# A change to a kernel

A Trainium2 kernel in Tile for eight cores. Each change is traced through the code before it is run; then its result is given, and at the end why.

## The inputs

From the reference program:

~~~python
D_MODEL = 1024
BATCH = 1
SEQ = 512
DEPTH = 1
MIX_WIDTH = D_MODEL
HEAD_DIM = 64
A_WIDTH = D_MODEL // 4
B_WIDTH = D_MODEL // 2
C_WIDTH = D_MODEL // 4
A_HEADS = A_WIDTH // HEAD_DIM
B_HEADS = B_WIDTH // HEAD_DIM
C_GROUPS = C_WIDTH // HEAD_DIM
IN_COLS = 2 * A_WIDTH + 3 * B_WIDTH + 2 * C_WIDTH
CHUNK = 128
MOBA_BLOCK = 256
MOBA_TOPK = 3
Q_BLK = 64
CONV_WIDTH = 31
MEM_LEN = 256
X_HEADS = 4
X_HEAD_DIM = D_MODEL // X_HEADS
D_FF = 4 * D_MODEL
EPS = 1e-6
kernel_name = "hymba_style_gmlp_moba_conformer_hybrid"
_drawn_inputs = setup_float32
def setup_float32(seed: int = 0) -> dict:
    key = jax.random.key(0)
    ks = jax.random.split(key, 24)
    f32 = jnp.float32
    L = DEPTH
    def nrm(k, shape, scale):
        return jax.random.normal(k, shape, f32) * scale
    def gain(k, shape):
        return 1.0 + 0.05 * jax.random.normal(k, shape, f32)
    return {
        "x": nrm(ks[0], (BATCH, SEQ, D_MODEL), 1.0),
        "mem": nrm(ks[1], (BATCH, MEM_LEN, D_MODEL), 1.0),
        "pre_mix_g": gain(ks[2], (L, D_MODEL)),
        "w_in": nrm(ks[3], (L, D_MODEL, IN_COLS), D_MODEL ** -0.5),
        "gate_ln_g": gain(ks[4], (L, A_WIDTH)),
        "gate_ln_b": nrm(ks[5], (L, A_WIDTH), 0.02),
        "w_s": nrm(ks[6], (L, A_HEADS, CHUNK, CHUNK), CHUNK ** -0.5),
        "b_s": nrm(ks[7], (L, A_HEADS, CHUNK), 0.02),
        "w_dw": nrm(ks[8], (L, CONV_WIDTH, C_WIDTH), CONV_WIDTH ** -0.5),
        "b_dw": nrm(ks[9], (L, C_WIDTH), 0.02),
        "conv_gn_g": gain(ks[10], (L, C_WIDTH)),
        "conv_gn_b": nrm(ks[11], (L, C_WIDTH), 0.02),
        "w_out": nrm(ks[12], (L, MIX_WIDTH, D_MODEL), MIX_WIDTH ** -0.5),
        "post_mix_g": gain(ks[13], (L, D_MODEL)),
        "pre_x_g": gain(ks[14], (L, D_MODEL)),
        "mem_g": gain(ks[15], (L, D_MODEL)),
        "w_xq": nrm(ks[16], (L, D_MODEL, D_MODEL), D_MODEL ** -0.5),
        "w_xkv": nrm(ks[17], (L, D_MODEL, 2 * D_MODEL), D_MODEL ** -0.5),
        "w_xo": nrm(ks[18], (L, D_MODEL, D_MODEL), D_MODEL ** -0.5),
        "post_x_g": gain(ks[19], (L, D_MODEL)),
        "pre_ffn_g": gain(ks[20], (L, D_MODEL)),
        "w_ff1": nrm(ks[21], (L, D_MODEL, D_FF), D_MODEL ** -0.5),
        "w_ff2": nrm(ks[22], (L, D_FF, D_MODEL), D_FF ** -0.5),
        "post_ffn_g": gain(ks[23], (L, D_MODEL)),
    }
def setup_float32(seed=0):
    import zlib
    import numpy as np
    out = dict(_drawn_inputs(seed))
    spreads = {}
    factors = {'gate_ln_g': 3.277, 'gate_ln_b': 6.839, 'b_s': 5.301, 'b_dw': 2.715, 'conv_gn_b': 5.599}
    for name, (base, spread) in spreads.items():
        noise = np.random.default_rng([zlib.crc32(name.encode()), seed]).standard_normal(out[name].shape)
        drawn = base * np.exp(spread * noise) if base else spread * noise
        out[name] = __import__('jax').numpy.asarray(drawn.astype(out[name].dtype))
    for name, factor in factors.items():
        out[name] = (out[name] * factor).astype(out[name].dtype)
    return out
def setup_inputs():
    return {k: jnp.asarray(v).astype(jnp.bfloat16) for k, v in setup_float32(0).items()}
~~~

## The kernel

This version passes the check below. Parts that the changes do not touch are left out, as marked.

~~~python
import numpy as np
import ml_dtypes
from concourse import bass, mybir
AXES = ("core_a", "core_b", "hbm")
G8 = [list(range(8))]
NEG = -1.0e30
EPS = 1e-6
def input_shard_spec():
    return {
        "w_ff1": (None, None, AXES),
        "w_ff2": (None, AXES, None),
    }
def _consts():
    bf = ml_dtypes.bfloat16
    i = np.arange(128)
    eye = np.eye(128)
    mask_q = np.where(i[None, :] <= i[:, None], 0.0, NEG)
    mask_k = np.where(i[:, None] <= i[None, :], 0.0, NEG)
    ones = np.ones((128, 128))
    blk64 = (i[:, None] // 64 == i[None, :] // 64) / 64.0
    blk8 = (i[:, None] // 8 == i[None, :] // 8) / 1024.0
    tril = (i[:, None] <= i[None, :]).astype(np.float64)
# ... lines 23 to 28 left out
    for m in range(3):
        sele[32 + m, 16 + m] = 1.0
    cen = np.eye(64) - 1.0 / 64
    ca = np.concatenate([eye, ones], axis=1).astype(bf)
    cb = np.concatenate([mask_q, mask_k, blk64, blk8, tril, sel], axis=1).astype(bf)
    kaug = np.zeros((8, 2, 512))
    perm = np.zeros((8, 128, 128))
    t = np.arange(512)
    for h in range(8):
# ... lines 38 to 41 left out
        for m in range(64):
            src = m if par == 0 else (m + 32) % 64
            perm[h, [src, 64 + src], 64 + m] = 1.0
            perm[h, [src, 64 + src], 0:64] = cen[m]
    return ca, cb, kaug.astype(bf), perm.astype(bf), sele[:, 0:32].astype(bf)
def kernel(tc, ins, outs):
    nc = tc.nc
    bf = mybir.dt.bfloat16
    f32 = mybir.dt.float32
    AL = mybir.AluOpType
    AF = mybir.ActivationFunctionType
    ET = mybir.EngineType
    X = mybir.AxisListType.X
    V, S, T, P, Y = nc.vector, nc.scalar, nc.tensor, nc.gpsimd, nc.sync
    ds = bass.ds
    ca_np, cb_np, kaug_np, perm_np, sele_np = _consts()
    c_ca = nc.inline_tensor(ca_np, name="c_ca")
# ... lines 59 to 64 left out
    def gate(later, earlier):
        tc.add_manual_dep(later.ins, earlier.ins.name,
                          mybir.DependencyInfo(mybir.DependencyClass.Sync, mybir.DependencyReason.DATA), reason="load order")
    with tc.sbuf_pool(name="sb", bufs=1) as sb, tc.sbuf_pool(name="wk", bufs=2) as wk, \
            tc.psum_pool(name="ps", bufs=1) as ps:
        def t(shape, dt, name):
            return sb.tile(shape, dt, name=name)
        def bank(name, shape=None):
            return ps.tile(shape or [128, 512], f32, tag="p", bufs=7, name=name)
        bsa = t([128, 8, 24], f32, "bsa")
        yall = t([128, 8, 64], bf, "yall")
        mT = t([128, 256, 8], bf, "mT")
        kv = t([128, 8, 512], bf, "kv")
# ... lines 78 to 82 left out
        with tc.manual_schedule(engines={ET.PE, ET.Activation, ET.DVE, ET.SP, ET.Pool}), \
                tc.collective(replica_groups=G8, shared_outs=[b[:] for b in landing], sems=len(landing)) as cc:
            def exchange(dst, dst_ap, src_ap, **kw):
                j = next(n for n, b in enumerate(landing) if b is dst)
                inc = cc.remote_dma_broadcast_einops(dst_ap, src_ap, remote_sem=cc.sems[j], **kw)
                cc.wait_inc(cc.sems[j], inc, acquire=[dst[:]])
            ca = t([128, 2, 128], bf, "ca")
            eye, ones = ca[:, 0, :], ca[:, 1, :]
            xt = [t([128, 1024], bf, f"x{i}") for i in range(4)]
            vecs = t([128, 128], bf, "vecs")
            cvec = t([128, 128], bf, "cvec")
# ... lines 94 to 106 left out
            for i in (1, 3):
                S.dma_start(out=xt[i][:], in_=x_d[128 * i:128 * i + 128, :])
            S.preload_act_table_set("natural_log_exp_and_others")
            vec0 = t([8, 128], bf, "vec0")
            Y.dma_start(out=xt[0][:], in_=x_d[0:128, :])
            Y.dma_start(out=vec0[:], in_=ins["pre_mix_g"][0].rearrange("(k p) -> k p", p=128))
            Y.dma_start(out=xt[2][:], in_=x_d[256:384, :])
            pid = nc.sync.partition_id()
            grp = pid // 2
            wva = t([128, 8, 128], bf, "wva")
            Y.dma_start(out=wva[:, :, 0:64], in_=w_in[:, :, ds(pid * 64 + 1536, 64)])
            Y.dma_start(out=wva[:, :, 64:96], in_=w_in[:, :, ds(pid * 32 + 256, 32)])
            Y.dma_start(out=wva[:, :, 96:128], in_=w_in[:, :, ds(pid * 32, 32)])
            wag = t([128, 8, 128], bf, "wag")
            Y.dma_start(out=wag[:, :, 0:64], in_=w_in[:, :, ds(grp * 64 + 2048, 64)])
            Y.dma_start(out=wag[:, :, 64:128], in_=w_in[:, :, ds(grp * 64 + 2304, 64)])
            memo = t([32, 1024], bf, "memo")
            Y.dma_start(out=memo[:], in_=ins["mem"][0][ds(pid * 32, 32), :])
            wqk = t([128, 8, 128], bf, "wqk")
            Y.dma_start(out=wqk[:, :, 0:64], in_=w_in[:, :, ds(pid * 64 + 512, 64)])
            Y.dma_start(out=wqk[:, :, 64:128], in_=w_in[:, :, ds(pid * 64 + 1024, 64)])
            cb = t([128, 6, 128], bf, "cb")
            mask_q, mask_k, blk64, blk8, tril, sel = [cb[:, j, :] for j in range(6)]
            sele = t([128, 32], bf, "sele")
            Y.dma_start(out=cb[:].rearrange("p a b -> p (a b)"), in_=c_cb[:, :])
            qT = t([66, 512], bf, "qT")
            kT = t([66, 512], bf, "kT")
            V.memset(qT[64:66, :], 1.0)
            Y.dma_start(out=kT[64:66, :], in_=c_kaug[ds(pid, 1), :, :].rearrange("a p t -> (a p) t"))
            wkv = t([128, 8, 256], bf, "wkv")
            w_xkv = ins["w_xkv"][0].rearrange("(k p) c -> p k c", p=128)
            Y.dma_start(out=wkv[:, :, 0:128], in_=w_xkv[:, :, ds(pid * 128, 128)])
            Y.dma_start(out=wkv[:, :, 128:256], in_=w_xkv[:, :, ds(pid * 128 + 1024, 128)])
            bs = t([1, 128], bf, "bs")
            Y.dma_start(out=bs[:], in_=ins["b_s"][0][ds(grp, 1), :])
            lng = t([128, 32], bf, "lng")
            lnb = t([128, 32], bf, "lnb")
            Y.dma_start(out=lng[:], in_=ins["gate_ln_g"][0:1, ds(pid * 32, 32)].broadcast_to([128, 32]))
            Y.dma_start(out=lnb[:], in_=ins["gate_ln_b"][0:1, ds(pid * 32, 32)].broadcast_to([128, 32]))
            gmr = t([32, 1024], bf, "gmr")
            Y.dma_start(out=gmr[:], in_=ins["mem_g"][0:1, :].broadcast_to([32, 1024]))
            memg = t([32, 1024], bf, "memg")
            xown = t([64, 1024], bf, "xown")
            Y.dma_start(out=xown[:], in_=x_d[ds(pid * 64, 64), :])
            qid = P.partition_id()
            qgrp = qid // 2
            perm = t([128, 128], bf, "perm")
            P.dma_start(out=cvec[0:31, 0:64], in_=ins["w_dw"][0][:, ds(qgrp * 64, 64)])
            P.dma_start(out=cvec[0:30, 64:128], in_=ins["w_dw"][0][1:31, ds(qgrp * 64, 64)])
            for n, name in enumerate(["b_dw", "conv_gn_g", "conv_gn_b"]):
                P.dma_start(out=cvec[32 + n:33 + n, 0:64], in_=ins[name][0:1, ds(qgrp * 64, 64)])
            P.dma_start(out=perm[:], in_=c_perm[ds(qid, 1), :, :].rearrange("a p t -> (a p) t"))
            P.dma_start(out=sele[:], in_=c_sele[:, :])
            ws = t([128, 128], bf, "ws")
            P.dma_start(out=ws[:], in_=ins["w_s"][0][ds(qgrp, 1), :, :].rearrange("a p t -> (a p) t"))
            wms = [ps.tile([128, 512], f32, tag="w", bufs=1, name="wm")]
            def heat(n):
                for _ in range(n):
                    T.matmul(wms[-1][:], lhsT=warm[:, 0:128], rhs=warm[:], start=True, stop=True)
            heat(8)
            hT = t([128, 8, 512], bf, "hT")
            ss = [t([128, 2], f32, f"ss{i}") for i in range(2)]
            dgr = [t([128, 128], bf, f"dgr{i}") for i in range(4)]
            gmix = t([128, 8], f32, "gmix")
            gp0 = bank("gp0", [128, 8])
            T.matmul(gp0[:], lhsT=vec0[:], rhs=eye[0:8, 0:8], start=True, stop=True)
            heat(3)
            def x_stat(i):
                junk = wk.tile([128, 1024], bf, name="junk")
                acc = ss[i // 2][:, i % 2:i % 2 + 1]
                if i % 2 == 0:
                    V.scalar_tensor_tensor(junk[:], xt[i][:], 2.0 ** -10, xt[i][:], op0=AL.mult, op1=AL.mult, accum_out=acc)
                else:
                    S.activation(junk[:], xt[i][:], AF.Square, scale=1.0 / 32, accum_out=acc)
            def x_rstd(j):
                S.activation(ss[j][:], ss[j][:], AF.Ln, bias=EPS)
                S.activation(ss[j][:], ss[j][:], AF.Exp, scale=-0.5)
                for i in range(2):
                    V.tensor_scalar(dgr[2 * j + i][:], eye, ss[j][:, i:i + 1], None, op0=AL.mult)
            tr = {}
            def x_tr(i):
                pa, pb = bank("tr0"), bank("tr1")
                for k in range(8):
                    T.matmul((pa if k < 4 else pb)[:, 128 * (k % 4):128 * (k % 4) + 128], lhsT=xt[i][:, 128 * k:128 * k + 128],
                             rhs=dgr[i][:], start=(k % 4 == 0), stop=(k % 4 == 3), skip_group_check=True)
                tr[i] = pa, pb
            def x_out(i, h, by, ks=range(4)):
                c = slice(128 * i, 128 * i + 128)
                p = tr[i][h]
                if by is S:
                    for k in ks:
                        S.activation(hT[:, 4 * h + k, c], p[:, 128 * k:128 * k + 128], AF.Copy, scale=gmix[:, 4 * h + k:4 * h + k + 1])
                elif by is P:
                    S.activation(hT[:, 4 * h:4 * h + 4, c], p[:].rearrange("p (k t) -> p k t", k=4), AF.Copy)
# ... lines 201 to 207 left out
            def va_mm(i):
                if not vab:
                    vab.append(bank("va"))
                for k in range(8):
                    T.matmul(vab[0][:, 128 * i:128 * i + 128], lhsT=hT[:, k, 128 * i:128 * i + 128], rhs=wva[:, k, :],
                             start=(i == 0 and k == 0), stop=(i == 3 and k == 7), skip_group_check=True)
            ag = []
            th = t([64, 2, 256], f32, "th")
            def ag_mm(h):
                ag.append(bank("ag", [128, 256]))
                for k in range(8):
                    T.matmul(ag[h][:], lhsT=wag[:, k, :], rhs=hT[:, k, 256 * h:256 * h + 256], start=(k == 0), stop=(k == 7))
            def gated(h):
                c = 256 * h
                V.scalar_tensor_tensor(y2[0:64, 32 + c:288 + c], th[:, h, :], 1.0, ag[h][0:64, :], op0=AL.add, op1=AL.mult)
                V.tensor_copy(y2[64:128, 31 + c:287 + c], y2[0:64, 32 + c:288 + c])
# ... lines 224 to 229 left out
            x_tr(0)
            heat(1)
            x_tr(1)
            x_out(0, 1, P)
            x_out(0, 0, V)
            x_rstd(1)
            x_out(1, 1, P)
            heat(2)
            x_out(1, 0, V)
            x_tr(2)
# ... lines 240 to 265 left out
            mjunk = wk.tile([128, 1024], bf, name="junk")
            S.activation(mjunk[0:32, :], memo[:], AF.Square, scale=1.0 / 32, accum_out=mss[:])
            vu = t([128, 4, 64], bf, "vu")
            S.activation(vu[:], va3[:, :, 64:128], AF.Gelu)
            S.activation(vaug[:, :, 0:64], va3[:, :, 0:64], AF.Copy)
            S.preload_act_table_set("natural_log_exp_and_others")
            bst = t([128, 4, 6], f32, "bst")
            for i in range(4):
                last_bn = V.bn_stats(bst[:, i, :], vu[:, i, 0:32])
            exchange(bsa, bsa[:], bst[:].rearrange("p a b -> p (a b)"), repeat="R p f -> S p R f")
            P.tensor_tensor(memg[:], memo[:], gmr[:], op=AL.mult)
            for n, name in enumerate(["pre_mix_g", "post_mix_g", "pre_x_g", "mem_g", "post_x_g", "pre_ffn_g", "post_ffn_g"]):
                P.dma_start(out=vecs[8 * n:8 * n + 8, :], in_=ins[name][0].rearrange("(k p) -> k p", p=128))
            wo = t([128, 8, 1024], bf, "wo")
            w_out = ins["w_out"][0]
            wob = w_out[256:768, :].rearrange("(r p) c -> p r c", p=64)
            woa = w_out[0:256, :].rearrange("(r p) c -> p r c", p=32)
            woc = w_out[768:1024, :].rearrange("(r p) c -> p r c", p=32)
            def load_wo(h):
                rr = slice(4 * h, 4 * h + 4)
                return [Y.dma_start(out=dst, in_=src)
                        for dst, src in ((wo[0:64, rr], wob[:, rr]), (wo[64:96, rr], woa[:, rr]), (wo[96:128, rr], woc[:, rr]))]
            load_wo(0)
            gate(Y.dma_start(out=wo[0:64, 4:8], in_=wob[:, 4:8]), last_bn)
            wxq = t([128, 8, 1024], bf, "wxq")
            w_xq = ins["w_xq"][0].rearrange("(k p) c -> p k c", p=128)
            qp = []
            def qk_mm(h):
                qp.append([bank("qp", [128, 256]) for j in range(2)])
                for k in range(8):
                    for j in range(2):
                        T.matmul(qp[h][j][64 * j:64 * j + 64, :], lhsT=wqk[:, k, 64 * j:64 * j + 64], rhs=hT[:, k, 256 * h:256 * h + 256],
                                 start=(k == 0), stop=(k == 7), tile_position=(0, 64 * j))
            def qk_out(h):
                c = slice(256 * h, 256 * h + 256)
                V.tensor_copy(kT[0:64, c], qp[h][1][64:128, :])
                if h == 0:
                    V.tensor_copy(qT[0:64, c], qp[h][0][0:64, :])
                else:
                    S.activation(qT[0:64, c], qp[h][0][0:64, :], AF.Copy)
            yT = t([128, 512], bf, "yT")
            att = {}
            def att_s(i):
                c = slice(128 * i, 128 * i + 128)
                n = 128 * (i + 1)
                sp = bank("sp")
                T.matmul(sp[:, 0:n], lhsT=qT[:, c], rhs=kT[:, 0:n], start=True, stop=False, skip_group_check=True)
                T.matmul(sp[:, c], lhsT=eye, rhs=mask_q, start=False, stop=True, skip_group_check=True)
                mx = t([128, 1], f32, f"mx{i}")
                V.reduce_max(mx[:], sp[:, 0:n], axis=X)
                dg = t([128, 128], bf, f"dg{i}")
                V.tensor_scalar(dg[:], eye, mx[:], -1.0, op0=AL.mult, op1=AL.mult)
                att[i] = dg
            def att_t(i):
                c = slice(128 * i, 128 * i + 128)
                n = 128 * (i + 1)
                dg = att[i]
                tp = bank("tp")
                for j in range(i + 1):
                    T.matmul(tp[:, 128 * j:128 * j + 128], lhsT=kT[:, 128 * j:128 * j + 128], rhs=qT[:, c], start=(j == 0), stop=False,
                             skip_group_check=True)
                T.matmul(tp[:, c], lhsT=eye, rhs=mask_k, start=False, stop=False, skip_group_check=True)
                T.matmul(tp[:, 0:n].rearrange("p (j q) -> p j q", q=128), lhsT=ones, rhs=dg[:].unsqueeze(1).broadcast_to([128, i + 1, 128]),
                         start=False, stop=True, skip_group_check=True)
                pT = t([128, 512], bf, f"pT{i}")
                S.activation(pT[:, 0:n], tp[:, 0:n], AF.Exp, scale=0.125)
                att[i] = pT
            def att_v(i, out, first, last):
                pT = att[i]
                for j in range(i + 1):
                    T.matmul(out, lhsT=vaug[:, j, :], rhs=pT[:, 128 * j:128 * j + 128], start=(first and j == 0), stop=(last and j == i),
                             skip_group_check=True)
            cv = ps.tile([128, 256], f32, tag="w", bufs=1, name="cv")
            def conv(lo, hi):
                for m in range(lo, hi):
                    for hf in range(2):
                        T.matmul(cv[64 * hf:64 * hf + 64, :] if m < 16 else cv[64 * hf:64 * hf + 64, :].rearrange("p (a t) -> p a t", a=2),
                                 lhsT=cw[:, m, :], start=(m == 0), stop=(m == 16), tile_position=(0, 64 * hf),
                                 rhs=y2[:, 256 * hf + 2 * m + 2:256 * hf + 2 * m + 258] if m < 16 else
                                 ones.unsqueeze(1).broadcast_to([128, 2, 128]))
            qk_mm(0)
# ... lines 347 to 349 left out
            for hf in range(2):
                T.matmul(small[64 * hf:64 * hf + 64, 0:2], lhsT=perm[:, 64:128], rhs=wcb[:], start=True, stop=True,
                         tile_position=(0, 64 * hf), skip_group_check=True)
            gnc = t([128, 2], f32, "gnc")
            V.tensor_copy(gnc[:], small[:, 0:2])
            qk_out(1)
            conv(0, 6)
            S.activation(mss[:], mss[:], AF.Ln, bias=EPS)
            S.activation(mss[:], mss[:], AF.Exp, scale=-0.5)
            dm = t([32, 32], bf, "dm")
            V.tensor_scalar(dm[:], eye[0:32, 0:32], mss[:], None, op0=AL.mult)
            att_s(0)
            att_s(1)
            conv(6, 10)
            mv = t([128, 4, 2], f32, "mv")
            bsa4 = bsa[:].rearrange("p r (i s) -> p i r s", i=4)
            for n in range(4):
                V.bn_aggr(mv[:, n, :], bsa4[:, n])
            rsa = t([128, 4], f32, "rsa")
            S.activation(rsa[:], mv[:, :, 1], AF.Ln, bias=EPS)
            S.activation(rsa[:], rsa[:], AF.Exp, scale=-0.5)
            utp = bank("utp", [32, 512])
            for i in range(4):
                T.matmul(utp[:, 128 * i:128 * i + 128], lhsT=vu[:, i, 32:64], rhs=eye, start=(i == 0), stop=(i == 3), skip_group_check=True)
            uT = t([32, 512], f32, "uT")
            S.activation(uT[:], utp[:], AF.Copy)
            att_s(2)
            att_s(3)
            conv(10, 17)
            sqc = t([128, 256], bf, "sqc")
            S.activation(sqc[:], cv[:], AF.Square)
            att_t(0)
            mp = bank("mp", [128, 8, 32])
            for k in range(8):
                T.matmul(mp[:, k, :], lhsT=memg[:, 128 * k:128 * k + 128], rhs=dm[:], start=(k == 0), stop=(k == 7), skip_group_check=True)
            mo = t([128, 32, 8], bf, "mo")
            last_m = S.activation(mo[:].rearrange("p t k -> p k t"), mp[:], AF.Copy)
            exchange(mT, mT[:].rearrange("p (r t) k -> p r (t k)", r=8), mo[:].rearrange("p t k -> p (t k)"), repeat="R p f -> S p R f")
            Y.dma_start(out=wo[64:96, 4:8], in_=woa[:, 4:8])
            Y.dma_start(out=wo[96:128, 4:8], in_=woc[:, 4:8])
            gate(Y.dma_start(out=wxq[:, 0:2], in_=w_xq[:, 0:2]), last_m)
            Y.dma_start(out=wxq[:, 2:4], in_=w_xq[:, 2:4])
            att_t(1)
            wps = bank("wps", [128, 128])
            T.matmul(wps[:], lhsT=ws[:], rhs=eye, start=True, stop=True)
            wsT = t([128, 128], bf, "wsT")
            vr = bank("vr", [128, 256])
            T.matmul(vr[:], lhsT=blk64, rhs=sqc[:], start=True, stop=True)
            rsc = t([128, 256], f32, "rsc")
            S.activation(rsc[:], vr[:], AF.Ln, bias=EPS)
            S.activation(rsc[:], rsc[:], AF.Exp, scale=-0.5)
# ... lines 401 to 417 left out
            T.matmul(mxp[:].rearrange("p (i t) -> p i t", i=4), lhsT=ones[0:1, 0:32], rhs=bs[:].unsqueeze(1).broadcast_to([1, 4, 128]),
                     start=True, stop=False, skip_group_check=True)
            for i in range(4):
                T.matmul(mxp[:, 128 * i:128 * i + 128], lhsT=vlb[:, i, :], rhs=wsT[:], start=False, stop=(i == 3), skip_group_check=True)
            att_v(2, op3[0][:, 256:384], False, True)
            op3.append(bank("op", [128, 128]))
# ... lines 424 to 428 left out
            S.activation(lr012[:], op3[0][64:128, :], AF.Ln)
            S.activation(lr012[:], lr012[:], AF.Exp, scale=-1.0)
            lr3 = t([64, 128], f32, "lr3")
            S.activation(lr3[:], op3[1][64:128, :], AF.Ln)
            S.activation(lr3[:], lr3[:], AF.Exp, scale=-1.0)
            V.tensor_tensor(yT[64:96, :], mxp[:], uT[:], op=AL.mult)
            V.scalar_tensor_tensor(yT[96:128, 0:256], xc[0:32, :], gnc[0:32, 1:2], zc[0:32, :], op0=AL.add, op1=AL.mult)
            V.scalar_tensor_tensor(yT[96:128, 256:512], xc[64:96, :], gnc[64:96, 1:2], zc[64:96, :], op0=AL.add, op1=AL.mult)
            kvs = t([128, 512], bf, "kvs")
            kp = bank("kp", [128, 256])
            for k in range(8):
                T.matmul(kp[:], lhsT=wkv[:, k, 0:128], rhs=mT[:, :, k], start=(k == 0), stop=(k == 7))
            vp = bank("vp", [128, 256])
            for j in range(2):
                for k in range(8):
                    T.matmul(vp[:, 128 * j:128 * j + 128], lhsT=mT[:, 128 * j:128 * j + 128, k], rhs=wkv[:, k, 128:256],
                             start=(j == 0 and k == 0), stop=(j == 1 and k == 7), skip_group_check=True)
            late_y = V.tensor_tensor(yT[0:64, 0:384], op3[0][0:64, :], lr012[:], op=AL.mult)
            last_y = V.tensor_tensor(yT[0:64, 384:512], op3[1][0:64, :], lr3[:], op=AL.mult)
            wms.append(ps.tile([128, 512], f32, tag="w", bufs=1, name="wm"))
            exchange(yall, yall[:], yT[:], rearrange="R p (S t) -> S p R t")
            gate(Y.dma_start(out=wxq[:, 4:8], in_=w_xq[:, 4:8]), late_y)
            gps = bank("gps", [128, 64])
            T.matmul(gps[:], lhsT=vecs[:], rhs=eye[:, 0:64], start=True, stop=True)
            gc = t([128, 64], f32, "gc")
            V.tensor_copy(gc[:], gps[:])
            g_pm, g_px, _, g_pox, g_pf = [gc[:, 8 * n:8 * n + 8] for n in range(1, 6)]
            g3p = bank("g3p", [128, 128])
            T.matmul(g3p[:], lhsT=sel, rhs=vecs[:], start=True, stop=True)
            g3 = t([128, 128], f32, "g3")
            V.tensor_copy(g3[:], g3p[:])
# ... lines 460 to 462 left out
            V.tensor_tensor(g2f[:], g_pox, g_pf, op=AL.mult)
            def b8(col, n=64):
                return col.unsqueeze(2).broadcast_to([128, 8, n])
            xop = bank("xop", [128, 8, 64])
            for k in range(8):
                T.matmul(xop[:, k, :], lhsT=xown[:, 128 * k:128 * k + 128], rhs=eye[0:64, 0:64],
                         start=(k == 0), stop=(k == 7), skip_group_check=True)
            xo = t([128, 8, 64], bf, "xo")
            S.activation(xo[:], xop[:], AF.Copy)
            V.tensor_copy(kvs[:, 0:256], kp[:])
            last_kv = S.activation(kvs[:, 256:512], vp[:], AF.Copy)
            exchange(kv, kv[:], kvs[:], repeat="R p f -> S p R f")
            wxo = t([128, 8, 1024], bf, "wxo")
            w_xo = ins["w_xo"][0].rearrange("(k p) c -> p k c", p=128)
            for h in range(2):
                for q in range(2):
                    ch = (slice(None), slice(4 * q, 4 * q + 4), slice(512 * h, 512 * h + 512))
                    gate(Y.dma_start(out=wxo[ch], in_=w_xo[ch]), last_kv)
            wf1 = t([128, 8, 512], bf, "wf1")
            Y.dma_start(out=wf1[:], in_=ins["w_ff1"][0].rearrange("(k p) c -> p k c", p=128))
            wf2 = t([128, 4, 1024], bf, "wf2")
            xg = t([128, 8, 64], bf, "xg")
            V.tensor_tensor(xg[:], xo[:], b8(g_px), op=AL.mult)
            def proj(w, rhs, name, mid=None):
                yps = [bank(name, [128, 4, 64]) for h in range(2)]
                for h in range(2):
                    for r in range(8):
                        for m in range(4):
                            T.matmul(yps[h][:, m, :], lhsT=w[:, r, 512 * h + 128 * m:512 * h + 128 * m + 128], rhs=rhs[r // 4][:, r % 4, :],
                                     start=(r == 0 and m == 0), stop=(r == 7 and m == 3), skip_group_check=True)
                return yps
            def b4(col, h):
                return col[:, 4 * h:4 * h + 4].unsqueeze(2).broadcast_to([128, 4, 64])
            def post_norm(yps, gcomb, xgres, name, done, fill, gpost, cuts):
                sq = wk.tile([128, 8, 64], bf, name="sq")
                t1 = [wk.tile([128, 4, 64], bf, name=f"t1{h}") for h in range(2)]
                t2 = wk.tile([128, 8, 64], bf, name="t2")
                for h in range(2):
                    S.activation(sq[:, 4 * h:4 * h + 4], yps[h][:], AF.Square)
                    V.tensor_tensor(t1[h][:], yps[h][:], b4(gcomb, h), op=AL.mult)
                fill(0)
                V.tensor_tensor(t2[:, 0:4], yps[0][:], b4(gpost, 0), op=AL.mult)
                sp_ = bank("ssp", [128, 64])
                for k in range(8):
                    T.matmul(sp_[:], lhsT=mean_m, rhs=sq[:, k, :], start=(k == 0), stop=(k == 7))
                r = wk.tile([128, 64], f32, name="r")
                S.activation(r[:], sp_[:], AF.Ln, bias=EPS)
                rb = wk.tile([128, 64], bf, name="rb")
                S.activation(rb[:], r[:], AF.Exp, scale=-0.5)
                og = []
                for a, b in cuts:
                    og.append(t([128, b - a, 64], bf, f"{name}{a}"))
                    for h in range(2):
                        lo, hi = max(a, 4 * h), min(b, 4 * h + 4)
                        if lo < hi:
                            tt = t1[h][:, lo - 4 * h:hi - 4 * h]
                            V.tensor_tensor(tt, tt, rb[:].unsqueeze(1).broadcast_to([128, hi - lo, 64]), op=AL.mult)
                            made = V.tensor_tensor(og[-1][:, lo - a:hi - a], tt, xgres[:, lo:hi], op=AL.add)
                    done(og[-1], len(og) - 1, made)
                fill(1)
                for k in range(4, 8):
                    S.activation(t2[:, k, :], yps[1][:, k - 4, :], AF.Copy, scale=gpost[:, k:k + 1])
                return og, rb, t2
            def plain_norm(t2, rb, xres, name):
                oo = t([128, 8, 64], bf, name)
                V.tensor_tensor(t2[:], t2[:], rb[:].unsqueeze(1).broadcast_to([128, 8, 64]), op=AL.mult)
                V.tensor_tensor(oo[:], t2[:], xres, op=AL.add)
                return oo
            yp = proj(wo, (yall[:, 0:4], yall[:, 4:8]), "yp")
            x1g, rb1, t2x = post_norm(yp, g1x[:], xg, "x1g", lambda *_: None, lambda n: heat(2), g_pm, [(0, 4), (4, 8)])
            qp2 = proj(wxq, x1g, "qp2")
            x1 = plain_norm(t2x, rb1, xo[:], "x1")
            sq1 = t([128, 8, 64], bf, "sq1")
            S.activation(sq1[:], x1[:], AF.Square)
            q2 = [t([128, 4, 64], bf, f"q2{h}") for h in range(2)]
            V.tensor_copy(q2[0][:], qp2[0][:])
            V.tensor_copy(q2[1][:], qp2[1][:])
            sc = t([128, 1], f32, "sc")
            def row_scale():
                s1p = bank("s1p", [128, 2])
                for k in range(8):
                    for hp in range(2):
                        T.matmul(s1p[64 * hp:64 * hp + 64, 0:1], lhsT=sq1[:, k, :], rhs=mean_m[:, 0:1], start=(k == 0), stop=(k == 7),
                                 tile_position=(0, 64 * hp), skip_group_check=True)
                S.activation(sc[:], s1p[:, 0:1], AF.Ln, bias=EPS)
                S.activation(sc[:], sc[:], AF.Exp, scale=-0.5, bias=-float(np.log(16.0)))
            p2 = [t([128, 256], bf, f"p2{h}") for h in range(2)]
            mx2 = [t([128, 1], f32, f"mx2{h}") for h in range(2)]
            sm2 = [t([128, 1], f32, f"sm2{h}") for h in range(2)]
            dg2 = [t([128, 128], bf, f"dg2{h}") for h in range(2)]
            pt2 = [t([128, 2, 128], bf, f"pt2{h}") for h in range(2)]
            xs = [bank("xs", [128, 256]) for hh in range(2)]
            for hh in range(2):
                for half in range(2):
                    for hp in range(2):
                        r = 2 * (2 * hh + hp) + half
                        T.matmul(xs[hh][64 * hp:64 * hp + 64, :], lhsT=q2[hh][:, r % 4, :], rhs=kv[:, r, 0:256],
                                 start=(half == 0), stop=(half == 1), tile_position=(0, 64 * hp), skip_group_check=True)
                if hh == 0:
                    row_scale()
                V.reduce_max(mx2[hh][:], xs[hh][:], axis=X)
                V.tensor_scalar(mx2[hh][:], mx2[hh][:], sc[:], -1.0, op0=AL.mult, op1=AL.mult)
                S.activation(p2[hh][:], xs[hh][:], AF.Exp, bias=mx2[hh][:], scale=sc[:], accum_out=sm2[hh][:])
            heat(5)
            for hh in range(2):
                V.reciprocal(sm2[hh][:], sm2[hh][:])
                V.tensor_scalar(dg2[hh][:], eye, sm2[hh][:], None, op0=AL.mult)
            o2 = [t([128, 4, 64], bf, f"o2{h}") for h in range(2)]
            ptp = [bank("ptp", [128, 2, 128]) for hh in range(2)]
            ovp = [bank("ovp", [128, 4, 64]) for hh in range(2)]
            def x_pt(hh):
                for mc in range(2):
                    T.matmul(ptp[hh][:, mc, :], lhsT=p2[hh][:, 128 * mc:128 * mc + 128], rhs=dg2[hh][:],
                             start=(mc == 0), stop=(mc == 1), skip_group_check=True)
            def x_o(hh):
                for hp in range(2):
                    for half in range(2):
                        r = 2 * (2 * hh + hp) + half
                        for mc in range(2):
                            T.matmul(ovp[hh][:, r % 4, :], lhsT=kv[:, r, 256 + 128 * mc:384 + 128 * mc],
                                     rhs=pt2[hh][:, mc, 64 * hp:64 * hp + 64],
                                     start=(hp == 0 and half == 0 and mc == 0), stop=(hp == 1 and half == 1 and mc == 1), skip_group_check=True)
            x_pt(0)
            S.activation(pt2[0][:], ptp[0][:], AF.Copy)
            x_pt(1)
            V.tensor_copy(pt2[1][:], ptp[1][:])
            x_o(0)
            S.activation(o2[0][:], ovp[0][:], AF.Copy)
            x_o(1)
            V.tensor_copy(o2[1][:], ovp[1][:])
            x1f = t([128, 8, 64], bf, "x1f")
            V.tensor_tensor(x1f[:], x1[:], b8(g_pf), op=AL.mult)
            heat(2)
            yp2 = proj(wxo, o2, "yp2")
            last_x2 = []
            def send_x2(og, h, made):
                last_x2.append(made)
                exchange(x2a[h], x2a[h][:].rearrange("p r k t -> p r (k t)"), og[:].rearrange("p k t -> p (k t)"),
                         repeat="R p f -> S p R f")
            x2g, rb2, t2x = post_norm(yp2, g2f[:], x1f, "x2g", send_x2, lambda n: heat(2) if n == 0 else heat(8), g_pox, pieces)
            gate(Y.dma_start(out=wf2[:], in_=ins["w_ff2"][0].rearrange("(k p) c -> p k c", p=128)), last_x2[-1])
            x2 = plain_norm(t2x, rb2, x1[:], "x2")
            x2f = t([128, 4, 128], f32, "x2f")
            ms2b = t([128, 4], bf, "ms2b")
            def own_rows():
                x2t = t([128, 512], bf, "x2t")
                S.activation(x2t[:].rearrange("p (t g) -> p g t", g=8), x2[:], AF.Copy)
                x2p = bank("x2p", [128, 4, 128])
                for c in range(4):
                    T.matmul(x2p[:, c, :], lhsT=x2t[:, 128 * c:128 * c + 128], rhs=eye,
                             start=(c == 0), stop=(c == 3), skip_group_check=True)
                V.tensor_copy(x2f[:], x2p[:])
                ms2 = t([128, 4], f32, "ms2")
                for c in range(4):
                    j2 = wk.tile([128, 128], bf, name="j2")
                    S.activation(j2[:], x2f[:, c, :], AF.Square, accum_out=ms2[:, c:c + 1])
                V.tensor_copy(ms2b[:], ms2[:])
# ... lines 620 to 631 left out
            for m in range(4):
                rl = wk.tile([128, 512], bf, name="rl")
                S.activation(rl[:], fp[m][:], AF.Relu)
                rv = rl[:].rearrange("p (r c t) -> p r c t", r=8, c=4)
                V.tensor_tensor(f1[:, m, :].rearrange("p (c r t) -> p r c t", c=4, r=8), rv, rv, op=AL.mult)
            V.tensor_scalar(e2[:], msp[:], EPS, None, op0=AL.add)
            V.tensor_tensor(e2[:], e2[:], e2[:], op=AL.mult)
            V.tensor_scalar(e2[:], e2[:], EPS, None, op0=AL.mult)
            f2p, fins = {}, {}
            def ff2(c):
                f2p[c] = [bank("f2p") for nh in range(2)]
                for m in range(4):
                    for nh in range(2):
                        T.matmul(f2p[c][nh][:], lhsT=f1[:, m, 128 * c:128 * c + 128], rhs=wf2[:, m, 512 * nh:512 * nh + 512],
                                 start=(m == 0), stop=(m == 3))
            def send_part(c, pc):
                exchange(part[c], part[c][:], pc[:].rearrange("p (g e) -> p g e", g=8), rearrange="R (S t) g e -> S (t g) R e")
            def ff2_out(c):
                pc = wk.tile([128, 1024], bf, name="pc")
                V.tensor_copy(pc[:, 0:512], f2p[c][0][:])
                S.activation(pc[:, 512:1024], f2p[c][1][:], AF.Copy)
                send_part(c, pc)
            def ff2_strip(c, lo, n):
                fb = bank("f2p", [128, n])
                for m in range(4):
                    T.matmul(fb[:], lhsT=f1[:, m, 128 * c:128 * c + 128], rhs=wf2[:, m, lo:lo + n], start=(m == 0), stop=(m == 3))
                return fb
            def fin_sum(c):
# ... lines 660 to 670 left out
                j3 = wk.tile([128, 128], bf, name="j2")
# ... lines 672 to 677 left out
            def fin(c):
# ... lines 679 to 681 left out
                fr = wk.tile([128, 1], f32, name="fr")
                S.activation(fr[:], fm[:, 0:1], AF.Ln, bias=e2[:, c:c + 1])
                S.activation(fr[:], fr[:], AF.Exp, scale=-0.5)
                fo = wk.tile([128, 128], bf, name="fo")
# ... lines 686 to 691 left out
            def store(c):
                o = outs[0][0].rearrange("(r c t) d -> c r t d", r=8, c=4)
                if c < 3:
                    return [Y.dma_start(out=o[c], in_=oa[c][:])]
                return [Y.dma_start(out=o[3, :, 8 * n:8 * n + 8], in_=oa[3 + n][:]) for n in range(2)]
# ... lines 697 to 704 left out
            pc3 = wk.tile([128, 1024], bf, name="pc")
# ... lines 706 to 723 left out
~~~

## The check

Each version is built for the chip and then run in the instruction-level simulator with its race detector on. The run must end, and the outputs must be finite and agree with the reference within bounds. A version can fail by a data race, a semaphore race, a deadlock, NaN or inf, wrong values, a read of memory that it has not written, or a refusal by the build. The simulator fills memory that was never written with NaN and refuses most reads of bytes that still belong to an earlier tile. Tile gives a tile its slot at its first write; tiles of one tag take their slots in the order in which the code first writes them, while other ready work may be reordered; a deadlock over slots is found when the kernel is built.

## Change 1, to the kernel above

~~~diff
--- before.py
+++ after.py
@@ -7,6 +7,7 @@
 EPS = 1e-6
 def input_shard_spec():
     return {
+        "w_xkv": (None, None, AXES),
         "w_ff1": (None, None, AXES),
         "w_ff2": (None, AXES, None),
     }
@@ -134,9 +135,7 @@
             V.memset(qT[64:66, :], 1.0)
             Y.dma_start(out=kT[64:66, :], in_=c_kaug[ds(pid, 1), :, :].rearrange("a p t -> (a p) t"))
             wkv = t([128, 8, 256], bf, "wkv")
-            w_xkv = ins["w_xkv"][0].rearrange("(k p) c -> p k c", p=128)
-            Y.dma_start(out=wkv[:, :, 0:128], in_=w_xkv[:, :, ds(pid * 128, 128)])
-            Y.dma_start(out=wkv[:, :, 128:256], in_=w_xkv[:, :, ds(pid * 128 + 1024, 128)])
+            Y.dma_start(out=wkv[:], in_=ins["w_xkv"][0].rearrange("(k p) c -> p k c", p=128))
             bs = t([1, 128], bf, "bs")
             Y.dma_start(out=bs[:], in_=ins["b_s"][0][ds(grp, 1), :])
             lng = t([128, 32], bf, "lng")
@@ -286,9 +285,12 @@
                 return [Y.dma_start(out=dst, in_=src)
                         for dst, src in ((wo[0:64, rr], wob[:, rr]), (wo[64:96, rr], woa[:, rr]), (wo[96:128, rr], woc[:, rr]))]
             load_wo(0)
-            gate(Y.dma_start(out=wo[0:64, 4:8], in_=wob[:, 4:8]), last_bn)
+            Y.dma_start(out=wo[0:64, 4:8], in_=wob[:, 4:8])
+            gate(Y.dma_start(out=wo[64:96, 4:8], in_=woa[:, 4:8]), last_bn)
+            Y.dma_start(out=wo[96:128, 4:8], in_=woc[:, 4:8])
             wxq = t([128, 8, 1024], bf, "wxq")
             w_xq = ins["w_xq"][0].rearrange("(k p) c -> p k c", p=128)
+            Y.dma_start(out=wxq[:, 0:1], in_=w_xq[:, 0:1])
             qp = []
             def qk_mm(h):
                 qp.append([bank("qp", [128, 256]) for j in range(2)])
@@ -360,6 +362,14 @@
             V.tensor_scalar(dm[:], eye[0:32, 0:32], mss[:], None, op0=AL.mult)
             att_s(0)
             att_s(1)
+            mp = bank("mp", [128, 8, 32])
+            for k in range(8):
+                T.matmul(mp[:, k, :], lhsT=memg[:, 128 * k:128 * k + 128], rhs=dm[:], start=(k == 0), stop=(k == 7), skip_group_check=True)
+            mo = t([128, 32, 8], bf, "mo")
+            last_m = S.activation(mo[:].rearrange("p t k -> p k t"), mp[:], AF.Copy)
+            exchange(mT, mT[:].rearrange("p (r t) k -> p r (t k)", r=8), mo[:].rearrange("p t k -> p (t k)"), repeat="R p f -> S p R f")
+            for a, b in ((1, 3), (3, 5), (5, 6)):
+                gate(Y.dma_start(out=wxq[:, a:b], in_=w_xq[:, a:b]), last_m)
             conv(6, 10)
             mv = t([128, 4, 2], f32, "mv")
             bsa4 = bsa[:].rearrange("p r (i s) -> p i r s", i=4)
@@ -379,16 +389,6 @@
             sqc = t([128, 256], bf, "sqc")
             S.activation(sqc[:], cv[:], AF.Square)
             att_t(0)
-            mp = bank("mp", [128, 8, 32])
-            for k in range(8):
-                T.matmul(mp[:, k, :], lhsT=memg[:, 128 * k:128 * k + 128], rhs=dm[:], start=(k == 0), stop=(k == 7), skip_group_check=True)
-            mo = t([128, 32, 8], bf, "mo")
-            last_m = S.activation(mo[:].rearrange("p t k -> p k t"), mp[:], AF.Copy)
-            exchange(mT, mT[:].rearrange("p (r t) k -> p r (t k)", r=8), mo[:].rearrange("p t k -> p (t k)"), repeat="R p f -> S p R f")
-            Y.dma_start(out=wo[64:96, 4:8], in_=woa[:, 4:8])
-            Y.dma_start(out=wo[96:128, 4:8], in_=woc[:, 4:8])
-            gate(Y.dma_start(out=wxq[:, 0:2], in_=w_xq[:, 0:2]), last_m)
-            Y.dma_start(out=wxq[:, 2:4], in_=w_xq[:, 2:4])
             att_t(1)
             wps = bank("wps", [128, 128])
             T.matmul(wps[:], lhsT=ws[:], rhs=eye, start=True, stop=True)
@@ -435,19 +435,15 @@
             V.scalar_tensor_tensor(yT[96:128, 0:256], xc[0:32, :], gnc[0:32, 1:2], zc[0:32, :], op0=AL.add, op1=AL.mult)
             V.scalar_tensor_tensor(yT[96:128, 256:512], xc[64:96, :], gnc[64:96, 1:2], zc[64:96, :], op0=AL.add, op1=AL.mult)
             kvs = t([128, 512], bf, "kvs")
-            kp = bank("kp", [128, 256])
-            for k in range(8):
-                T.matmul(kp[:], lhsT=wkv[:, k, 0:128], rhs=mT[:, :, k], start=(k == 0), stop=(k == 7))
-            vp = bank("vp", [128, 256])
+            zp = [bank("zp", [128, 256]) for j in range(2)]
             for j in range(2):
                 for k in range(8):
-                    T.matmul(vp[:, 128 * j:128 * j + 128], lhsT=mT[:, 128 * j:128 * j + 128, k], rhs=wkv[:, k, 128:256],
-                             start=(j == 0 and k == 0), stop=(j == 1 and k == 7), skip_group_check=True)
+                    T.matmul(zp[j][:], lhsT=wkv[:, k, 128 * j:128 * j + 128], rhs=mT[:, :, k], start=(k == 0), stop=(k == 7))
             late_y = V.tensor_tensor(yT[0:64, 0:384], op3[0][0:64, :], lr012[:], op=AL.mult)
             last_y = V.tensor_tensor(yT[0:64, 384:512], op3[1][0:64, :], lr3[:], op=AL.mult)
             wms.append(ps.tile([128, 512], f32, tag="w", bufs=1, name="wm"))
             exchange(yall, yall[:], yT[:], rearrange="R p (S t) -> S p R t")
-            gate(Y.dma_start(out=wxq[:, 4:8], in_=w_xq[:, 4:8]), late_y)
+            gate(Y.dma_start(out=wxq[:, 6:8], in_=w_xq[:, 6:8]), late_y)
             gps = bank("gps", [128, 64])
             T.matmul(gps[:], lhsT=vecs[:], rhs=eye[:, 0:64], start=True, stop=True)
             gc = t([128, 64], f32, "gc")
@@ -469,8 +465,8 @@
                          start=(k == 0), stop=(k == 7), skip_group_check=True)
             xo = t([128, 8, 64], bf, "xo")
             S.activation(xo[:], xop[:], AF.Copy)
-            V.tensor_copy(kvs[:, 0:256], kp[:])
-            last_kv = S.activation(kvs[:, 256:512], vp[:], AF.Copy)
+            V.tensor_copy(kvs[:, 0:256], zp[0][:])
+            last_kv = S.activation(kvs[:, 256:512], zp[1][:], AF.Copy)
             exchange(kv, kv[:], kvs[:], repeat="R p f -> S p R f")
             wxo = t([128, 8, 1024], bf, "wxo")
             w_xo = ins["w_xo"][0].rearrange("(k p) c -> p k c", p=128)
@@ -538,6 +534,17 @@
             V.tensor_copy(q2[0][:], qp2[0][:])
             V.tensor_copy(q2[1][:], qp2[1][:])
             sc = t([128, 1], f32, "sc")
+            def v_tr(h, by):
+                vtp = bank("vtp")
+                for mc in range(2):
+                    for half in range(2):
+                        c = 256 * mc + 128 * half
+                        T.matmul(vtp[:, c:c + 128], lhsT=kv[:, 4 + h, 256 * half + 128 * mc:256 * half + 128 * mc + 128], rhs=eye,
+                                 start=(c == 0), stop=(c == 384), skip_group_check=True)
+                if by is S:
+                    S.activation(xt[h][:, 0:512], vtp[:], AF.Copy)
+                else:
+                    V.tensor_copy(xt[h][:, 0:512], vtp[:])
             def row_scale():
                 s1p = bank("s1p", [128, 2])
                 for k in range(8):
@@ -556,14 +563,15 @@
                 for half in range(2):
                     for hp in range(2):
                         r = 2 * (2 * hh + hp) + half
-                        T.matmul(xs[hh][64 * hp:64 * hp + 64, :], lhsT=q2[hh][:, r % 4, :], rhs=kv[:, r, 0:256],
+                        T.matmul(xs[hh][64 * hp:64 * hp + 64, :], lhsT=q2[hh][:, r % 4, :], rhs=kv[:, r // 2, 256 * half:256 * half + 256],
                                  start=(half == 0), stop=(half == 1), tile_position=(0, 64 * hp), skip_group_check=True)
                 if hh == 0:
                     row_scale()
                 V.reduce_max(mx2[hh][:], xs[hh][:], axis=X)
                 V.tensor_scalar(mx2[hh][:], mx2[hh][:], sc[:], -1.0, op0=AL.mult, op1=AL.mult)
                 S.activation(p2[hh][:], xs[hh][:], AF.Exp, bias=mx2[hh][:], scale=sc[:], accum_out=sm2[hh][:])
-            heat(5)
+            v_tr(0, S)
+            v_tr(1, V)
             for hh in range(2):
                 V.reciprocal(sm2[hh][:], sm2[hh][:])
                 V.tensor_scalar(dg2[hh][:], eye, sm2[hh][:], None, op0=AL.mult)
@@ -579,12 +587,14 @@
                     for half in range(2):
                         r = 2 * (2 * hh + hp) + half
                         for mc in range(2):
-                            T.matmul(ovp[hh][:, r % 4, :], lhsT=kv[:, r, 256 + 128 * mc:384 + 128 * mc],
+                            T.matmul(ovp[hh][:, r % 4, :], lhsT=xt[r // 2][:, 256 * mc + 128 * half:256 * mc + 128 * half + 128],
                                      rhs=pt2[hh][:, mc, 64 * hp:64 * hp + 64],
                                      start=(hp == 0 and half == 0 and mc == 0), stop=(hp == 1 and half == 1 and mc == 1), skip_group_check=True)
+            v_tr(2, S)
             x_pt(0)
             S.activation(pt2[0][:], ptp[0][:], AF.Copy)
             x_pt(1)
+            v_tr(3, V)
             V.tensor_copy(pt2[1][:], ptp[1][:])
             x_o(0)
             S.activation(o2[0][:], ovp[0][:], AF.Copy)
~~~

### Trace

1. The hunks, in order.
 - Spec: `w_xkv` becomes sharded on its last axis, so each core holds 2048/8 = 256 columns.
 - `wkv` load: one Y DMA of `[128, 8, 256]` replaces two sliced ones.
 - `wo`/`wxq` loads: `wo[64:96, 4:8]` takes the `last_bn` gate, `wo[96:128, 4:8]` follows, and `wxq[:, 0:1]` is new.
 - `mp`, `mo` and the `mT` exchange move from after `att_t(0)` to after `att_s(1)`. `wxq` 1:3, 3:5 and 5:6 are gated on `last_m`.
 - `kp`, `vp` become two `zp` banks `[128, 256]`, and the gated tail load shrinks to `wxq[:, 6:8]`.
 - `kvs` copies read `zp[0]`, `zp[1]`.
 - New `v_tr(h, by)`: bank `vtp` (tag "p"), four transposes, a copy into `xt[h][:, 0:512]`.
 - `xs` reads `kv[:, r // 2, 256 * half:...]`. `heat(5)` becomes `v_tr(0, S)`, `v_tr(1, V)`.
 - `x_o` reads `xt[r // 2]`; `v_tr(2, S)` and `v_tr(3, V)` are added.

2. Sharded load: do the shapes agree? The local tensor is 1024 by 256, and `rearrange("(k p) c -> p k c", p=128)` gives `[128, 8, 256]`, equal to `wkv`. With shards in rank order, cores 0 to 3 hold K heads 0 to 3 and cores 4 to 7 hold V heads 0 to 3. The order of `AXES` against the rank is not printed. A permuted order would give wrong values, so this stays an open lesser risk.

3. Weight coverage. `wxq`: 0:1, 1:3, 3:5, 5:6, 6:8 make all eight k-slices. `wo[:, 4:8]`: rows 0:64, 64:96 and 96:128 are all loaded. Could a gate on the Y queue form a cycle? `last_bn` needs only `vu`, whose inputs were loaded earlier on Y. `last_m` needs `memo`, `gmr`, `dm` and `memg`, whose loads also precede it. No cycle comes from these gates.

4. The moved `mp`. It needs `memg` (written on P before the `vecs` loads) and `dm` (written on V just before `att_s(0)`, from `mss`, whose Ln and Exp precede it on S). Both are written first. The bank has one reader, the `mo` activation. The `sp` banks of `att_s(0)` and `att_s(1)` are read by `reduce_max`, which needs nothing from `mp`. The partly left-out lines 347 to 349 hold some of the neighbours; the printed ones show no circular wait here.

5. `zp`. For j=0, `wkv[:, k, 0:128]` is stationary and `mT[:, :, k]` moves 256 columns, with start at k=0 and stop at k=7. j=1 uses columns 128:256 in its own bank. The output is [128 channels, 256 tokens], so each `kvs` half is full. Core r lands in `kv[:, r]`.

6. K scores, first trip: hh=0, half=0, hp=0 gives r=0 and `kv[:, 0, 0:256]`. Middle: hh=0, half=1, hp=1 gives r=3 and `kv[:, 1, 256:512]`, head 1's second half. Last: r=7 gives `kv[:, 3, 256:512]`. These are the old columns 128r to 128r+127.

7. V: `v_tr(0)` reads `kv[:, 4, 0:128]` (mc=0, half=0), then `kv[:, 4, 256:384]`, then `kv[:, 4, 128:256]`, then `kv[:, 4, 384:512]`. The products with `eye` land at c = 0, 128, 256, 384, which fills one 2 KiB bank. Only c=0 has start. The Trainium skill's PSUM page says that such a first matmul clears the bank's written bits and later ones overwrite where the bit is clear, so the four blocks are sound. `x_o` then reads `xt[r // 2][:, 256 * mc + 128 * half:...]`, tokens by channels, as the matmul needs. The arithmetic agrees.

8. Which bytes does `xt[h]` own at that point? The tiles are made by `xt = [t([128, 1024], bf, f"x{i}") for i in range(4)]`, and `t` calls `sb.tile(shape, dt, name=name)` in the pool `name="sb", bufs=1`. No tag is passed, so the name serves as the tag, as it must for the repeated `wk` names such as "rl" and "junk" to rotate over two slots. The names are "x0", "x1", "x2", "x3".

9. Are those names used again? `x1 = plain_norm(t2x, rb1, xo[:], "x1")` runs `oo = t([128, 8, 64], bf, name)` with name "x1". `x2 = plain_norm(t2x, rb2, x1[:], "x2")` does so with "x2". So `xt[1]` and the residual `x1` share one slot, and `xt[2]` and the residual `x2` share another.

10. Order before the change: the last use of `xt[1]` was `x_tr(1)` or its statistic near the start. Its slot was free long before `plain_norm` wrote `x1`, so the sharing was harmless.

11. Order after the change, tag "x1": `xt[1]` is first written by its DMA. `x1` takes the slot at `V.tensor_tensor(oo[:], t2[:], xres, op=AL.add)`, right after `qp2 = proj(...)`. That write needs `xt[1]` released, and a release depends on all accessors. The accessors now include `V.tensor_copy(xt[h][:, 0:512], vtp[:])` from `v_tr(1, V)` and the `x_o(0)` matmuls with r = 2, 3, which read `xt[1]`.

12. Can those accessors run first? DVE is among the engines of `tc.manual_schedule`, so its written order stands. The `oo` add stands ahead of the `v_tr(1, V)` copy on it, so the copy cannot overtake. There is also a data cycle: `sq1` reads `x1`, `row_scale` reads `sq1`, `sc` scales `p2`, and `p2` feeds `x_pt`, `pt2` and then `x_o(0)`, the last reader of `xt[1]`. So `x1` waits for `xt[1]`'s release, which waits for `x_o(0)`, which waits for `x1`. Even reordering would not break this.

13. Tag "x2": `xt[2]` is last read in `x_o(1)` (r = 4, 5), and `x2` is written after `post_norm` of `yp2`, which follows from `o2`. That order is acyclic and closes. "x0" and "x3" have no second printed user.

14. Remaining: the added `vtp` banks each have one copy as reader. The removed `heat(5)` carried no data. Neither alters the finding.

15. Weighing: the shared slot "x1" gives a circular wait on every schedule, met when slots are assigned at build. The shard order would only matter in a run that completes. The forecast is a deadlock over the slot "x1".

Verdict before the run: it deadlocks (chance of passing: 6 in 100).

### Result

The version deadlocked.

~~~text
concourse.bass_interp.DeadlockException: Deadlock detected!
Tile x1_844 (needed by I-846, InstTensorTensor from kernel.py::525) is waiting for a slot of tag 'x1' (without tag= or offset=, a tile's tag is its name) of pool 'sb' (bufs=1); all of that tag's slots are held by x1_126.
If the tiles on a line above must be live at the same time, raise bufs= for their tag or give some of them another tag.
Core 0, ins I-848, InstActivation from kernel.py::532 deadlocked waiting for instruction I-846, InstTensorTensor from kernel.py::525 to complete in instruction I-848
Core 0, ins I-851, InstTensorCopy from kernel.py::534 deadlocked waiting for instruction I-846, InstTensorTensor from kernel.py::525 to start in instruction I-851
Core 0, ins I-852, InstTensorCopy from kernel.py::535 deadlocked waiting for instruction I-851, InstTensorCopy from kernel.py::534 to start in instruction I-852
Core 0, ins I-866, InstMatmult from kernel.py::566 deadlocked waiting for instruction I-851, InstTensorCopy from kernel.py::534 to complete in instruction I-866
Core 0, ins I-867, InstMatmult from kernel.py::566 deadlocked waiting for instruction I-851, InstTensorCopy from kernel.py::534 to complete in instruction I-867
Core 0, ins I-867, InstMatmult from kernel.py::566 deadlocked waiting for instruction I-866, InstMatmult from kernel.py::566 to start in instruction I-867
Core 0, ins I-868, InstMatmult from kernel.py::566 deadlocked waiting for instruction I-867, InstMatmult from kernel.py::566 to start in instruction I-868
Core 0, ins I-869, InstMatmult from kernel.py::566 deadlocked waiting for instruction I-851, InstTensorCopy from
~~~

## Trying a fix

Steps 9, 11 and 12 found this. x1_844 is the residual `x1`, first written by I-846 at line 525; x1_126 is `xt[1]`, holding the single slot. The repair separates their names; residual `x2` gets its own name too, though its order closes.

~~~diff
--- before.py
+++ after.py
@@ -528,5 +528,5 @@
             x1g, rb1, t2x = post_norm(yp, g1x[:], xg, "x1g", lambda *_: None, lambda n: heat(2), g_pm, [(0, 4), (4, 8)])
             qp2 = proj(wxq, x1g, "qp2")
-            x1 = plain_norm(t2x, rb1, xo[:], "x1")
+            x1 = plain_norm(t2x, rb1, xo[:], "x1res")
             sq1 = t([128, 8, 64], bf, "sq1")
             S.activation(sq1[:], x1[:], AF.Square)
@@ -612,5 +612,5 @@
             x2g, rb2, t2x = post_norm(yp2, g2f[:], x1f, "x2g", send_x2, lambda n: heat(2) if n == 0 else heat(8), g_pox, pieces)
             gate(Y.dma_start(out=wf2[:], in_=ins["w_ff2"][0].rearrange("(k p) c -> p k c", p=128)), last_x2[-1])
-            x2 = plain_norm(t2x, rb2, x1[:], "x2")
+            x2 = plain_norm(t2x, rb2, x1[:], "x2res")
             x2f = t([128, 4, 128], f32, "x2f")
             ms2b = t([128, 4], bf, "ms2b")
~~~

With tags of their own, `x1res` and `x2res` wait for no release of `xt[1]` or `xt[2]`, so the add runs and `row_scale`, `x_pt` and `x_o` follow. The two slots add 2 KiB per partition, a small sum beside the printed tiles. What remains is what the deadlock hid: the unprinted shard order of `w_xkv`, where a permuted order would mix heads, and turnover of the seven banks with the added `vtp`. Both look likely to hold. Chance of passing: 83 in 100.

The patched version was refused by the build.

~~~text
ValueError: Not enough space for pool "wk" with 17.8125 kb per partition, max_allocated=0 in MemoryType.SB. There was 16.15625 kb per partition left
Pool allocated at kernel.py:69
~~~

### A second try, on top of the first

The build stopped before slots were assigned, so the run says nothing against the first cause; the patch fell short on space. Pool `wk` needs 17.8125 kb per partition and 16.15625 kb were left. The tags `x1res` and `x2res` each take 1 KiB, `[128, 8, 64]` in bf16, so 18.15625 kb were left before them: 0.34375 kb to spare. Even one new tag of 1 KiB does not fit. The residual `x1` must therefore share a slot whose tile is dead by then. `wqk`, `[128, 8, 128]` in bf16, has 2 KiB on the same 128 partitions and is read only by `qk_mm`, whose products `qk_out(1)` evacuates long before `plain_norm`. The residual `x2` returns to the tag of `xt[2]`, where step 13 holds.

~~~diff
--- before.py
+++ after.py
@@ -528,5 +528,5 @@
             x1g, rb1, t2x = post_norm(yp, g1x[:], xg, "x1g", lambda *_: None, lambda n: heat(2), g_pm, [(0, 4), (4, 8)])
             qp2 = proj(wxq, x1g, "qp2")
-            x1 = plain_norm(t2x, rb1, xo[:], "x1res")
+            x1 = plain_norm(t2x, rb1, xo[:], "wqk")
             sq1 = t([128, 8, 64], bf, "sq1")
             S.activation(sq1[:], x1[:], AF.Square)
@@ -612,5 +612,5 @@
             x2g, rb2, t2x = post_norm(yp2, g2f[:], x1f, "x2g", send_x2, lambda n: heat(2) if n == 0 else heat(8), g_pox, pieces)
             gate(Y.dma_start(out=wf2[:], in_=ins["w_ff2"][0].rearrange("(k p) c -> p k c", p=128)), last_x2[-1])
-            x2 = plain_norm(t2x, rb2, x1[:], "x2res")
+            x2 = plain_norm(t2x, rb2, x1[:], "x2")
             x2f = t([128, 4, 128], f32, "x2f")
             ms2b = t([128, 4], bf, "ms2b")
~~~

No tag is new, so `sb` returns to its earlier size and `wk` fits with 0.34375 kb over. The residual `x1` waits only for the `qk_mm` matmuls, which need nothing from it, and `x2` waits for `x_o(1)`, which precedes it. A left-out later reader of `wqk` would bring the wait back, but none is likely. The shard order of `w_xkv` and the seven banks are still untested, and they are the main risk. Chance of passing: 85 in 100.

The patched version passed the check.

The pass confirms the cycle over "x1" is gone and that the rest of change 1 holds, shard order included; it was not run on a chip. The patch cures the fault and gives up no part of the change. "Must therefore share" is too strong: `P.tensor_tensor(memg[:], memo[:], gmr[:], op=AL.mult)` could write into `gmr`, freeing 2 KiB. That left-out lines read `wqk` no later was assumed.

## Why change 1 failed

The rule is that a tile takes its slot at its first write, once every access of the tile that holds the slot is done. With `bufs=1` and a tag that is only the name, as the message says, the last access of the earlier tile must not need the first write of the later tile of that name, or anything that follows that write. Before the change `xt[1]` had its last printed use early, which protected the residual.

On a chip. The build stops while the instructions are being ordered, so no program exists and nothing reaches a chip.

The trace in hindsight. The real cause was reached. Steps 8 to 12 decided it. One detail is false: step 3 says that the inputs of `vu` were loaded on Y, while `S.dma_start(out=xt[i][:], in_=x_d[128 * i:128 * i + 128, :])` loads `xt[1]` and `xt[3]`, which feed `hT` and so `vu`. Those loads stand earlier and carry no gate, so its finding of no gate cycle stands. Recounted: r = 2, 3 read `xt[1]`, r = 4, 5 read `xt[2]`, and the `wxq` slices cover 0 to 8. Step 2 left the shard order open; the patched version keeps that spec line and load, so the check settles it. Steps 4 to 7 on `mp`, `zp`, K and V are likewise borne out by that pass. So is step 13's closing of "x2", because the patched version keeps that shared tag. Step 4 touched left-out lines without resting the verdict on them.

To carry over. When a change reuses an old tile late as scratch in a `bufs=1` pool, search every allocation for the same tag, those in helpers that take a tile name included. Then check whether the later tile's first write must precede the new last access of the old one. Before giving a tile a tag of its own, check the space that is left per partition.
